# A change to a kernel

A Trainium2 kernel in raw Bass. Each change is traced through the code before it is run; then its result is given, and at the end why.

## The inputs

From the reference program:

~~~python
D_MODEL = 1024
BATCH = 1
SEQ = 256
DEPTH = 2
HEAD_DIM = 64
V_DIM = 2 * HEAD_DIM
ATTN_W = D_MODEL // 2
N_HEADS = ATTN_W // V_DIM
QK_W = N_HEADS * 2 * HEAD_DIM
CONV_W = D_MODEL // 2
CONV_K = 3
N_CONV_GROUPS = 8
D_FF = (((8 * D_MODEL) // 3 + 255) // 256) * 256
NUM_BUCKETS = 32
MAX_EXACT = NUM_BUCKETS // 2
MAX_DISTANCE = 128
Q_BLOCK = 128
NORM_EPS = 1e-6
SUBLN_EPS = 1e-5
COL_SIZES = (QK_W, QK_W, ATTN_W, CONV_W, CONV_W, CONV_W, D_MODEL, D_MODEL)
IN_COLS = sum(COL_SIZES)
kernel_name = "hybrid_diffattn_shortconv_macaron"
_drawn_inputs = setup_inputs
def setup_inputs(seed: int = 0) -> dict:
    key = jax.random.key(seed)
    ks = jax.random.split(key, 24)
    nrm = lambda k, shape, fan_in, s=1.0: jax.random.normal(k, shape, jnp.float32) * (s * fan_in ** -0.5)
    gain = lambda k, shape: 1.0 + 0.05 * jax.random.normal(k, shape, jnp.float32)
    return {
        "x": jax.random.normal(ks[0], (BATCH, SEQ, D_MODEL), jnp.float32),
        "norm_ffn1_g": gain(ks[1], (DEPTH, D_MODEL)),
        "ffn1_w_gate": nrm(ks[2], (DEPTH, D_MODEL, D_FF), D_MODEL),
        "ffn1_w_up": nrm(ks[3], (DEPTH, D_MODEL, D_FF), D_MODEL),
        "ffn1_w_down": nrm(ks[4], (DEPTH, D_FF, D_MODEL), D_FF),
        "norm_mix_g": gain(ks[5], (DEPTH, D_MODEL)),
        "w_in": nrm(ks[6], (DEPTH, D_MODEL, IN_COLS), D_MODEL),
        "lambda_q1": 0.1 * jax.random.normal(ks[7], (DEPTH, HEAD_DIM), jnp.float32),
        "lambda_k1": 0.1 * jax.random.normal(ks[8], (DEPTH, HEAD_DIM), jnp.float32),
        "lambda_q2": 0.1 * jax.random.normal(ks[9], (DEPTH, HEAD_DIM), jnp.float32),
        "lambda_k2": 0.1 * jax.random.normal(ks[10], (DEPTH, HEAD_DIM), jnp.float32),
        "subln_g": gain(ks[11], (DEPTH, V_DIM)),
        "rel_bias": 0.5 * jax.random.normal(ks[12], (NUM_BUCKETS, N_HEADS), jnp.float32),
        "conv_w": nrm(ks[13], (DEPTH, CONV_K, CONV_W), CONV_K),
        "w_branch_attn": nrm(ks[14], (DEPTH, ATTN_W, D_MODEL), ATTN_W),
        "w_branch_conv": nrm(ks[15], (DEPTH, CONV_W, D_MODEL), CONV_W),
        "w_out": nrm(ks[16], (DEPTH, D_MODEL, D_MODEL), D_MODEL),
        "norm_ffn2_g": gain(ks[17], (DEPTH, D_MODEL)),
        "ffn2_w_gate": nrm(ks[18], (DEPTH, D_MODEL, D_FF), D_MODEL),
        "ffn2_w_up": nrm(ks[19], (DEPTH, D_MODEL, D_FF), D_MODEL),
        "ffn2_w_down": nrm(ks[20], (DEPTH, D_FF, D_MODEL), D_FF),
        "final_g": gain(ks[21], (D_MODEL,)),
    }
def setup_inputs(seed=0):
    import zlib
    import numpy as np
    out = dict(_drawn_inputs(seed))
    spreads = {}
    factors = {'lambda_q2': 5.733}
    for name, (base, spread) in spreads.items():
        noise = np.random.default_rng([zlib.crc32(name.encode()), seed]).standard_normal(out[name].shape)
        drawn = base * np.exp(spread * noise) if base else spread * noise
        out[name] = __import__('jax').numpy.asarray(drawn.astype(out[name].dtype))
    for name, factor in factors.items():
        out[name] = (out[name] * factor).astype(out[name].dtype)
    return out
~~~

## The kernel

This version passes the check below. Parts that the changes do not touch are left out, as marked.

~~~python
import math
from contextlib import ExitStack, contextmanager
import numpy as np
import concourse.bass as bass
from concourse import mybir
F32 = mybir.dt.float32
F32R = mybir.dt.float32r
ACT = mybir.ActivationFunctionType
ALU = mybir.AluOpType
AX = mybir.AxisListType
P = 128
D_MODEL, SEQ, DEPTH = 1024, 256, 2
# ... lines 13 to 26 left out
KT = D_MODEL // P
# ... lines 28 to 30 left out
COLS = PAIR * P
UK = 4
RING = 4
# ... lines 34 to 41 left out
LAST_K = UK * COLS // HALF
# ... lines 43 to 47 left out
VK = UK * COLS // ATTN_W
# ... lines 49 to 53 left out
GK = UK * COLS // (2 * COLS)
GU_UNITS = KT // GK
# ... lines 56 to 94 left out
        before = {c: (c.fixed - first * step, c.moving) for c, step in per.items()}
# ... lines 96 to 102 left out
def wait(eng, *pairs):
    for _, value in pairs:
        if not isinstance(value, int):
            eng.compute_val(value)
    for sem, value in pairs:
        eng.wait_ge(sem, value)
def trunk(nc, x, norm_ffn1_g, ffn1_w_gate, ffn1_w_up, ffn1_w_down, norm_mix_g, w_in,
# ... lines 110 to 112 left out
    with ExitStack() as ctx:
# ... lines 114 to 119 left out
        raw = sb("raw", [RING, UK, COLS])
        w_hi = sb("w_hi", [RING, UK, COLS], F32R)
        w_lo = sb("w_lo", [RING, UK, COLS], F32R)
# ... lines 123 to 208 left out
        loaded = [sem(f"loaded{s}") for s in range(RING)]
# ... lines 210 to 213 left out
        hi_split = sem("hi_split")
# ... lines 215 to 222 left out
        x_new, squared, square_added, xg_ready, xm_hi, xm_lo = (sem(n) for n in (
            "x_new", "squared", "square_added", "xg_ready", "xm_hi", "xm_lo"))
# ... lines 225 to 254 left out
        lam_ready, hi_half = sem("lam_ready"), sem("hi_half")
# ... lines 256 to 270 left out
        def _(sp):
            split = Count(1)
            slot = [0]
            def load(src):
                s = slot[0] % RING
# ... lines 276 to 283 left out
                slot[0] += 1
            def by_rows(v, n):
                return v.rearrange("p (k h) n -> p k (h n)", k=n)
            def gate_up_unit(wg, wu, l, col, u):
                s = slot[0] % RING
                to = by_rows(raw[:, s, :, :], GK)
                halves = [rows(w, l)[:, u * GK:(u + 1) * GK, bass.ds(col, COLS)] for w in (wg, wu)]
# ... lines 291 to 296 left out
                slot[0] += 1
            def gate_up(wg, wu, l, first=None):
                for u in range(GU_UNITS):
# ... lines 300 to 302 left out
                with loop(sp, GU_ITERS, {split: GU_UNITS}, 1) as i:
                    for u in range(GU_UNITS):
# ... lines 305 to 318 left out
            def values(w, l):
                for k in range(0, KT, VK):
                    s = slot[0] % RING
                    wait(sp, (lo_split, split.now))
                    for n in range(VK):
                        sp.dma_start(by_rows(raw[:, s, :, :], VK)[:, n:n + 1, :], rows(w, l)[
                            :, k + n:k + n + 1, 2 * QK_W:2 * QK_W + ATTN_W]).then_inc(loaded[s], 16)
                    split.add()
                    slot[0] += 1
            def last_down(w, l):
                for c in range(2):
                    for k in range(0, FT, LAST_K):
                        s = slot[0] % RING
                        wait(sp, (lo_split, split.now))
                        for n in range(LAST_K):
                            sp.dma_start(by_rows(raw[:, s, :, :], LAST_K)[:, n:n + 1, :], rows(w, l)[
                                :, k + n:k + n + 1, cols_of(c)]).then_inc(loaded[s], 16)
                        split.add()
                        slot[0] += 1
# ... lines 338 to 453 left out
        def _(act):
# ... lines 455 to 466 left out
            slot = [0]
            units_done = Count(RING)
            def hi(tiles=UK):
                s = slot[0] % RING
                wait(act, (loaded[s], loads.now + 32), (used, split.now + 1))
                nc.scalar.copy(w_hi[:, s, 0:tiles, :], raw[:, s, 0:tiles, :]).then_inc(hi_split, 1)
                split.add()
                slot[0] += 1
                if slot[0] % RING == 0:
                    loads.add(32)
# ... lines 477 to 482 left out
            def moving_x(t, moving):
# ... lines 484 to 491 left out
                nc.scalar.copy(xm[:, at(t), 0:SEQ], xg[:, at(t), :]).then_inc(xm_hi, 1)
# ... lines 493 to 499 left out
            def two_sets(between=None):
                hi()
                hi()
                if between:
                    hi()
                copy_acc(3 if between else 2)
                if between:
                    between()
                hi()
                if not between:
                    hi()
                copy_acc(1 if between else 2)
# ... lines 512 to 557 left out
            def silu_of_set(*needs):
                units_done.add(GU_UNITS)
# ... lines 560 to 564 left out
            def first_gate_up():
                hi()
                hi()
                act.dma_start(onehot[0:NUM_BUCKETS, :], places).then_inc(places_loaded, 16)
                act.dma_start(table[0:NUM_BUCKETS, :], rel_bias).then_inc(table_loaded, 16)
                for p in range(XPAIRS):
                    act.wait_ge(xm_lo, p + 1)
                    nc.scalar.activation(squares[p][:, :, :].rearrange("p k n -> p (k n)"), turned_x[p],
                                         ACT.Square).then_inc(squared, 1)
                hi()
                for p in range(XPAIRS):
                    nc.scalar.copy(xt[:, at(p * PAIR), :].rearrange("p k n -> p (k n)"), turned_x[p]).then_inc(x_new, 1)
                hi()
            def places_rounded():
                act.wait_ge(places_loaded, 16)
                for n in range(2):
                    last = nc.scalar.copy(onehot_r[n * NUM_BUCKETS:(n + 1) * NUM_BUCKETS, :], onehot[0:NUM_BUCKETS, :])
                last.then_inc(onehot_ready, 1)
            def bias_copy():
                act.wait_ge(bias_spread, 1)
                for h in range(N_HEADS):
                    last = nc.scalar.copy(bias_rows[:, h, :], spread[h][:, 0:BIAS_LEN])
                last.then_inc(bias_copied, 1)
            def ffn(first=False, last=False):
                if first:
                    first_gate_up()
                else:
                    for _ in range(GU_UNITS):
                        hi()
                hi()
                norm_root()
                hi()
                silu_of_set((rstd_turned, norm.now))
                hi()
                hi()
                if first:
                    places_rounded()
                def gate_up(kt, b, moving):
                    hi()
                    hi()
                    silu_of_set()
                    hi()
                    hi()
                    rounded(kt, b, moving)
                gate_up(0, 0, False)
                per = {split: 2 * GU_UNITS, loads: 64, sets: 2, units_done: 2 * GU_UNITS, hidden: 2,
                       backs[0]: 16, backs[1]: 16}
                with loop(act, (GU_ITERS - 1) // 2, per, 1) as i:
                    for n in range(2):
                        gate_up(i * (2 * PAIR) + (n - 1) * PAIR, 1 - n, True)
                silu_of_set()
                if first:
                    bias_copy()
                rounded((GU_ITERS - 2) * PAIR, 1)
                if last:
                    last_down()
                    return
                done = 0
                for n, (i, k) in enumerate(DOWN_ORDER):
                    hi(down_tiles(n + LEAD))
                    if n + LEAD == DOWN_HID:
                        rounded((GU_ITERS - 1) * PAIR, 0)
                    if k == DOWN_UNITS - 1:
                        copy_acc(n + 1 - done)
                        moving_x(i * PAIR, False)
                        done = n + 1
            act.dma_start(gain_rows[0:KT, :], norm_ffn1_g[0].rearrange("(k p) -> k p", p=P)) \
                .then_inc(gain_loaded, 16)
            act.wait_ge(ones_ready, 2)
            have_table(ACT.Silu)
            def pair_hi(p):
                act.wait_ge(x_turned, p + 1)
                for k in range(PAIR):
                    last = nc.scalar.activation(xm[:, p * PAIR + k, 0:SEQ], turned_x[p][:, k * SEQ:(k + 1) * SEQ],
                                                ACT.Copy, scale=first_g[:, p * PAIR + k:p * PAIR + k + 1])
                last.then_inc(xm_hi, 1)
            squares = (square_sum, square, acc_lo[0], acc_lo[1])
            act.wait_ge(gain_ready, 1)
            pair_hi(0)
            act.wait_ge(loaded[0], 32)
            for half, done in ((slice(0, UK // 2), hi_half), (slice(UK // 2, UK), hi_split)):
# ... lines 646 to 655 stand in the diff
                ffn(l == 0)
                two_sets(norm_root)
                two_sets()
                for _ in range(4):
                    hi()
                wait(act, (rstd_turned, norm.now))
                units_done.add(4)
                for t, done in enumerate(((v_summed, layers.now + 1), (used, units_done.now))):
                    wait(act, done)
                    nc.scalar.activation(v_tok[:, t, :], acc[(sets.fixed + t) % ACCS][:, 0, :], ACT.Copy,
                                         scale=rstd_tok[:, t:t + 1]).then_inc(acc_summed, 1)
                sets.add(QT)
                have_table(ACT.Exp)
                if l == 0:
                    act.wait_ge(lam_summed, 1)
                    nc.scalar.activation(lam_exp[:, :, :], lam_sum[:, :].rearrange("p (s l) -> p s l", s=2),
                                         ACT.Exp).then_inc(lam_exped, 1)
                with loop(act, HEAD_ITERS, {split: 4, loads: 32, sets: 2, units_done: 4, head: 1}) as h:
                    head.add()
                    hi()
                    hi()
                    wait(act, (max_ready, head.now))
                    for t, (a, b) in enumerate(((SEQ, KEYS), (0, SEQ))):
                        for s in range(2):
                            last = nc.scalar.activation(expo[:, s, a:b], logits[:, s, a:b], ACT.Exp,
                                                        bias=neg_max[:, t, s:s + 1],
                                                        accum_out=row_sum[:, t, s:s + 1])
                    last.then_inc(exp_done, 1)
                    copy_acc(2)
                    hi()
                    hi()
                    copy_acc(2)
                    wait(act, (prob_turned, head.now))
                    nc.scalar.copy(prob_t[:, :], prob_t_ps).then_inc(prob_copied, 1)
                    wait(act, (pv_done, head.now))
                    act.reg_mov(spare, 0)
                    nc.scalar.copy(attn[:, bass.ds(h, 1)].rearrange("p o t d -> p (o t) d"),
                                   pv_ps).then_inc(pv_read, 1)
                layers.add()
                hi()
                hi()
                copy_acc(2)
                wait(act, (pv_read, head.now + 1))
                for h in range(N_HEADS):
                    for t in range(QT):
                        n = h * QT + t
                        last = nc.scalar.activation(part[:, n // 2, (n % 2) * V_DIM:(n % 2 + 1) * V_DIM],
                                                    attn[:, h, t, :], ACT.Square, accum_out=attn_sq[:, n:n + 1])
                last.then_inc(attn_squared, 1)
                hi()
                hi()
                copy_acc(2)
                hi()
                wait(act, (conv_in_ready, layers.now))
                for t in range(CONV_T):
                    tap = P_CONV + (CONV_K - 1) * CONV_T + t
                    last = nc.scalar.activation(conv[:, t, :], conv_in[:, t, :], ACT.Copy, scale=cur[:, tap:tap + 1])
                last.then_inc(conv_started, 1)
                wait(act, (attn_ms_ready, layers.now))
                nc.scalar.activation(attn_inv[:, :], attn_ms[:, :],
                                     ACT.Abs_reciprocal_sqrt).then_inc(attn_inv_ready, 1)
                hi()
                copy_acc(2)
                hi()
                wait(act, (attn_rstd_ready, layers.now))
                for h in range(N_HEADS):
                    for t in range(QT):
                        n = h * QT + t
                        last = nc.scalar.activation(attn[:, h, t, :], attn[:, h, t, :], ACT.Copy,
                                                    scale=attn_rstd[:, n:n + 1])
                last.then_inc(attn_scaled, 1)
                hi()
                copy_acc(2)
                hi()
                wait(act, (attn_turned, layers.now))
                for b in range(2):
                    last = nc.scalar.activation(
                        attn[:, 2 * b:2 * b + 2].rearrange("p h t d -> p (h t d)"), side[b], ACT.Copy,
                        scale=cur[:, P_SUBLN:P_SUBLN + 1])
                last.then_inc(attn_gained, 1)
                hi()
# ... lines 737 to 767 left out
        def _(dve):
# ... lines 769 to 781 left out
            slot = [0]
# ... lines 783 to 786 left out
            def lo(tiles=UK):
                s = slot[0] % RING
                wait(dve, (hi_split, split.now + 1))
                nc.vector.tensor_tensor(w_lo[:, s, 0:tiles, :], raw[:, s, 0:tiles, :], w_hi[:, s, 0:tiles, :],
                                        ALU.subtract).then_inc(lo_split, 1)
                split.add()
                slot[0] += 1
# ... lines 794 to 808 left out
            def moving_x(t, gains):
# ... lines 810 to 819 left out
                wait(dve, (xm_hi, pair.now))
                nc.vector.tensor_tensor(m_at[:, :, SEQ:2 * SEQ], g_at, m_at[:, :, 0:SEQ],
                                        ALU.subtract).then_inc(xm_lo, 1)
# ... lines 823 to 878 left out
            def last_down():
                stage = split.now - LEAD + RING
# ... lines 881 to 954 left out
            def ffn(g_next, new_layer=None, last=False, first=False):
                if first:
                    first_gate_up()
                else:
                    for _ in range(GU_UNITS):
# ... lines 960 to 978 left out
                per = {split: 2 * GU_UNITS, sets: 2, silus: 2, hidden: 2, written: 32 * QUARTERS, step: 0}
# ... lines 980 to 1007 left out
            dve.sem_inc(used, RING)
            dve.sem_inc(lo_split, RING)
# ... lines 1010 to 1015 left out
            def pair_lo(p):
                dve.wait_ge(xm_hi, p + 1)
# ... lines 1018 to 1023 left out
                last.then_inc(xm_lo, 1)
# ... lines 1025 to 1038 left out
            for l in range(DEPTH):
# ... lines 1040 to 1119 left out
                wait(dve, (attn_inv_ready, layers.now))
                refine(attn_rstd[:, :], attn_inv[:, :], attn_ms[:, :])
                dve.sem_inc(attn_rstd_ready, 1)
                lo()
                gate_pair(1, 0)
                wait(dve, (conv_started, layers.now))
                taps(0)
                lo()
                taps(1)
                lo()
                gate_pair(1, 1)
                nc.vector.tensor_tensor(conv, conv, conv_b, ALU.mult).then_inc(conv_ready, 1)
                lo()
                lo()
                gate_pair(2, 0)
                wait(dve, (attn_hi, layers.now))
                nc.vector.tensor_tensor(mix[:, 0:N_HEADS, SEQ:2 * SEQ],
                                        attn[:, :, :, :].rearrange("p h t d -> p h (t d)"),
                                        mix[:, 0:N_HEADS, 0:SEQ], ALU.subtract).then_inc(mix_lo, 1)
                lo()
                lo()
                wait(dve, (conv_hi, layers.now))
                nc.vector.tensor_tensor(mix[:, N_HEADS:, SEQ:2 * SEQ], conv, mix[:, N_HEADS:, 0:SEQ],
                                        ALU.subtract).then_inc(mix_lo, 1)
                gate_pair(2, 1)
                with loop(dve, BRANCH_ITERS, {split: 4, sets: 4, branch_pairs: 2, gated: 2}) as i:
                    before = split.now - LEAD + RING
                    for g in range(2):
                        gated.add()
                        for j in range(2):
                            lo()
                            n = 2 * g + j
                            g_at = gates[:, bass.ds(i * (2 * PAIR) + (g * KT + j * PAIR), PAIR), :]
                            p_at = part[:, j * PAIR:(j + 1) * PAIR, :]
                            dve.lower_ap(g_at)
                            if j == 0:
                                wait(dve, (gates_done, gated.now))
                            if g == 0:
                                wait(dve, (lo_split, split.now + RING))
                                take(p_at, merge_sets[n], g_at, ALU.mult, before + (n + 1))
                            else:
                                take(sums[j][:, :, :], merge_sets[n], g_at, ALU.mult, before + (n + 1))
                                taken()
                                nc.vector.tensor_tensor(p_at, p_at, sums[j][:, :, :],
                                                        ALU.add).then_inc(merged_ready, 1)
                    for j in range(2):
                        branch_pairs.add()
                        m_at = merged[:, bass.ds(i * (2 * PAIR) + j * PAIR, PAIR), :]
                        for ap in (m_at[:, :, 0:SEQ], m_at[:, :, SEQ:2 * SEQ]):
                            dve.lower_ap(ap)
                        wait(dve, (merged_hi, branch_pairs.now))
                        nc.vector.tensor_tensor(m_at[:, :, SEQ:2 * SEQ], part[:, j * PAIR:(j + 1) * PAIR, :],
                                                m_at[:, :, 0:SEQ], ALU.subtract).then_inc(merged_lo, 1)
                for i in range(OUT_ITERS):
                    before = split.now - LEAD + RING
                    for j in range(2):
                        for _ in range(2 if i else 3 - 2 * j):
                            lo()
                        t = (2 * i + j) * PAIR
                        x_at = xt[:, at(t), :]
                        take(x_at, acc[sets.fixed % ACCS], x_at, ALU.add,
                             before + (2 * (j + 1) if i else 3 + j))
                        taken()
                        dve.sem_inc(x_new, 1)
                        moving_x(t, cur[:, P_FFN2 + t:P_FFN2 + t + PAIR])
                join_squares()
                ffn(P_NEXT, last=l == DEPTH - 1)
        @block.tensor
        def _(pe):
            unit = Count()
            sets = Count()
            norm = Count()
            pairs = Count()
            hidden = Count()
            head = Count()
            layers = Count()
            mixes = Count()
            branch_pairs = Count()
            slot = [0]
            def by_rows(v, n):
# ... lines 1200 to 1219 stand in the diff
                        xh, _ = x_of(u * GK + k, t)
                        mm = nc.tensor.matmul(s[:, t, :], xh, wl[:, k], start=False, stop=(u, k) == (GU_UNITS - 1, GK - 1),
                                              skip_group_check=True)
                mm.then_inc(used, 1)
                unit.add()
                slot[0] += 1
            def gate_up_unit(s, u):
                r = slot[0] % RING
                wh, wl = by_rows(w_hi[:, r, :, :], GK), by_rows(w_lo[:, r, :, :], GK)
                wait(pe, (xm_lo, pairs.now - (XPAIRS - 1 - u)), (hi_split, unit.now + 1), (lo_split, unit.now + 1 + RING))
                for t in range(QT):
                    for k in range(GK):
                        xh, xl = x_of(u * GK + k, t)
                        nc.tensor.matmul(s[:, t, :], xh, wh[:, k], start=not u and not k, stop=False, skip_group_check=True)
                        nc.tensor.matmul(s[:, t, :], xl, wh[:, k], start=False, stop=False, skip_group_check=True)
                        mm = nc.tensor.matmul(s[:, t, :], xh, wl[:, k], start=False, stop=(u, k) == (GU_UNITS - 1, GK - 1),
                                              skip_group_check=True)
                mm.then_inc(used, 1)
                unit.add()
                slot[0] += 1
            def multiply(banks, x_tiles, first, last, *needs, halves=True):
                r = slot[0] % RING
                wait(pe, *needs, (hi_split, unit.now + 1), (lo_split, unit.now + 1 + RING))
                ends = len(x_tiles) - 1
                for k, x in enumerate(x_tiles):
                    for m in range(PAIR):
                        cols = slice(m * P, (m + 1) * P)
                        if halves:
                            nc.tensor.matmul(banks[:, m, :], w_hi[:, r, k, cols], x[:, 0:2 * SEQ],
                                             start=first and k == 0, stop=False, skip_group_check=True)
                        else:
                            for at_x in (0, SEQ):
                                nc.tensor.matmul(banks[:, m, 0:SEQ], w_hi[:, r, k, cols], x[:, at_x:at_x + SEQ],
                                                 start=first and k == 0 and at_x == 0, stop=False,
                                                 skip_group_check=True)
                    for m in range(PAIR):
                        cols = slice(m * P, (m + 1) * P)
                        mm = nc.tensor.matmul(banks[:, m, 0:SEQ], w_lo[:, r, k, cols], x[:, 0:SEQ],
                                              start=False, stop=last and k == ends, skip_group_check=True)
                mm.then_inc(used, 1)
                unit.add()
                slot[0] += 1
            def new_set(banks=None, ahead=ACCS):
                banks = acc[sets.fixed % ACCS] if banks is None else banks
                sets.add()
                wait(pe, (acc_summed, sets.now + ACCS - ahead))
                return banks
            def two_sets(tiles, made, count, in_turn=False, between=None, halves=True):
                banks = [None, None]
                order = [(j, n) for n in range(2) for j in range(2)] if in_turn else \
                    [(j, n) for j in range(2) for n in range(2)]
                for j, n in order:
                    if n == 0:
                        banks[j] = new_set()
                    if between and (j, n) == (1, 1):
                        between()
                    multiply(banks[j], [tiles[:, n * UK + k, :] for k in range(UK)], n == 0, n == 1,
                             (made, count.now - (1 - n) * UK // PAIR), halves=halves)
            def mean_square(kept=XPAIRS):
                wait(pe, (square_joined, norm.now + 1), (x_new, kept))
                nc.tensor.matmul(msq_ps, mean_ones[:, :], square_one[:, :], start=True,
                                 stop=True).then_inc(msq_summed, 1)
# ... lines 1282 to 1291 stand in the diff
                    gate_up_unit(s, u)
            def normed_sets(iterations):
                two_sets(xm, xm_lo, pairs, True, mean_square)
                with loop(pe, iterations, {unit: 4, sets: 2}, 1):
                    two_sets(xm, xm_lo, pairs)
            def last_down():
                wait(pe, (x_new, pairs.now), (msq_ready, norm.now))
                for t in range(QT):
                    for c in range(2):
                        for k in range(KT // 2):
                            mm = nc.tensor.transpose(back_ps[t][c][:, k * P:(k + 1) * P],
                                                     xt[:, c * KT // 2 + k, t * P:(t + 1) * P], ident[:, :])
                        mm.then_inc(x_back, 1)
                def three(bank, r, u, t, width=slice(0, HALF), apart=False):
                    for k in range(LAST_K):
                        kt = u * LAST_K + k
                        wh, wl = (w[:, r, :, :].rearrange("p (k h) n -> p k (h n)", k=LAST_K)[:, k, width]
                                  for w in (w_hi, w_lo))
                        xh, xl = (hm[:, kt, a + t * P:a + (t + 1) * P] for a in (0, SEQ))
                        nc.tensor.matmul(bank, xh, wh, start=not k if apart else kt == 0, stop=False,
                                         skip_group_check=True)
                        nc.tensor.matmul(bank, xl, wh, start=False, stop=False, skip_group_check=True)
                        mm = nc.tensor.matmul(bank, xh, wl, start=False, stop=kt == FT - 1, skip_group_check=True)
                    return mm
                s = None
                for c in range(2):
                    first, s = s, new_set()
                    apart = RING if c else 0
                    for u in range(LAST_UNITS):
                        r = slot[0] % RING
                        wait(pe, (hid_lo, hidden.now - (FT - (u + 1) * LAST_K) // PAIR), (hi_split, unit.now + 1),
                             (lo_split, unit.now + 1 + RING))
                        mm = three(s[:, 0, :], r, u, 0)
                        if u < LAST_UNITS - apart:
                            three(s[:, 1, :], r, u, 1).then_inc(used, 1)
                        unit.add()
                        slot[0] += 1
                    if apart:
                        mm.then_inc(last_block, 1)
                        for u in range(LAST_UNITS - apart, LAST_UNITS - 1):
                            three(s[:, 1, :], (slot[0] + u - LAST_UNITS) % RING, u, 1)
                        u, r = LAST_UNITS - 1, (slot[0] - 1) % RING
                        three(s[:, 1, 0:LAST_COLS], r, u, 1, slice(0, LAST_COLS)).then_inc(last_block, 1)
                        wait(pe, (y_ready, QT))
                        three(first[:, 1, 0:LAST_COLS], r, u, 1, slice(LAST_COLS, HALF), True).then_inc(last_block, 1)
            def ffn(first=False, last=False):
                if first:
                    first_gate_up()
                else:
                    gate_up()
                    mean_square()
                s = new_set()
                for u in range(GU_UNITS):
                    gate_up_unit(s, u)
                    if first and not u:
                        mean_square(1)
                gate_up()
                with loop(pe, (GU_ITERS - 1) // 2, {unit: 2 * GU_UNITS, sets: 2}, 1):
                    gate_up()
                    gate_up()
                if first:
                    pe.wait_ge(table_ready, 1)
                    pe.wait_ge(onehot_ready, 1)
                    for h in range(N_HEADS):
                        mm = nc.tensor.matmul(spread[h][:, 0:BIAS_LEN], table_r[0:2 * NUM_BUCKETS, h, :],
                                              onehot_r[0:2 * NUM_BUCKETS, :], start=True, stop=True)
                    mm.then_inc(bias_spread, 1)
                hidden.add(GU_ITERS)
                if last:
                    last_down()
                    return
                banks = {}
                for j, n in DOWN_ORDER:
                    if n == 0:
                        banks[j] = new_set()
                    tiles = range(n * UK, min((n + 1) * UK, FT))
                    multiply(banks[j], [hm[:, k, :] for k in tiles], n == 0, n == DOWN_UNITS - 1,
                             (hid_lo, hidden.now - (FT - 1 - tiles[-1]) // PAIR))
                pairs.add(XPAIRS)
            def warm(n):
                for _ in range(n):
                    nc.tensor.matmul(warm_ps, mean_ones[:, :], mean_ones[:, :], start=True, stop=True)
            def turn_pairs(*pairs_at):
                for b in pairs_at:
                    pe.wait_ge((x_first, x_loaded[0], x_loaded[1], x_loaded[1])[b], 16)
                    for k in range(2):
                        for t in range(QT):
                            col = (k * QT + t) * P
                            kt = 2 * b + k
                            mm = nc.tensor.transpose(turned_x[b][:, col:col + P], x_tok[:, t, kt * P:(kt + 1) * P],
                                                     ident[:, :])
                    mm.then_inc(x_turned, 1)
# ... lines 1384 to 1388 left out
            turn_pairs(0)
            warm(WARM_MORE)
            pairs.add(XPAIRS)
            for l in range(DEPTH):
# ... lines 1393 to 1400 left out
                def values():
                    banks = [new_set()[:, 0, :], None]
                    for u in range(KT // VK):
                        r = slot[0] % RING
                        wait(pe, (hi_split, unit.now + 1), (lo_split, unit.now + 1 + RING))
                        for t in range(QT):
                            if banks[t] is None:
                                banks[t] = new_set()[:, 0, :]
                            for k in range(VK):
                                wh, wl = (w[:, r, :, :].rearrange("p (k h) n -> p k (h n)", k=VK)[:, k]
                                          for w in (w_hi, w_lo))
                                kt = u * VK + k
                                xh, xl = (xm[:, kt, a + t * P:a + (t + 1) * P] for a in (0, SEQ))
                                ends = (u, k) == (KT // VK - 1, VK - 1)
                                nc.tensor.matmul(banks[t], xh, wh, start=kt == 0, stop=False, skip_group_check=True)
                                nc.tensor.matmul(banks[t], xl, wh, start=False, stop=False, skip_group_check=True)
                                mm = nc.tensor.matmul(banks[t], xh, wl, start=False, stop=ends,
                                                      skip_group_check=True)
# ... lines 1419 to 1422 left out
                        slot[0] += 1
# ... lines 1424 to 1489 left out
~~~

## The check

Each version is built for the chip and then run in the instruction-level simulator with its race detector on. The run must end, and the outputs must be finite and agree with the reference within bounds. A version can fail by a data race, a semaphore race, a deadlock, NaN or inf, wrong values, a read of memory that it has not written, or a refusal by the build. The simulator fills memory that was never written with NaN and refuses most reads of bytes that still belong to an earlier tile. The race detector takes semaphore waits and drains, with what follows from them, as order. Queue order serves between TensorE's matmuls and transposes, except in the row-tile case below; on another engine it does not order a compute instruction's write after an earlier compute instruction's read, whatever the distance. It also counts as data races, when nothing orders them, two engines on one PSUM bank and 32-partition quadrant, reads included; two matmuls from different row tiles of one tiling mode into one bank and quadrant; and two Pool instructions in which different Q7 cores both read or both write the same 16 partitions, the cores being counted from each operand's start partition. A wait on an engine's compute instruction covers its earlier compute instructions. Most reads of SBUF or PSUM bytes last written under another tensor's name are refused, padding included.

## Change 1, to the kernel above

~~~diff
--- before.py
+++ after.py
@@ -646,10 +646,10 @@
                 nc.scalar.copy(w_hi[:, 0, half, :], raw[:, 0, half, :]).then_inc(done, 1)
             split.add()
             slot[0] += 1
+            hi()
             pair_hi(1)
             hi()
             pair_hi(2)
-            hi()
             pair_hi(3)
             pair.add(XPAIRS)
             for l in range(DEPTH):
@@ -1200,20 +1200,18 @@
                 return v.rearrange("p (k h) n -> p k (h n)", k=n)
             def x_of(kt, t):
                 return (xm[:, kt, a + t * P:a + (t + 1) * P] for a in (0, SEQ))
-            def gate_up_in_two(s, u, between=None):
-                r = slot[0] % RING
-                wh, wl = by_rows(w_hi[:, r, :, :], GK), by_rows(w_lo[:, r, :, :], GK)
-                if u:
-                    wait(pe, (xm_lo, u + 1), (hi_split, u + 1))
+            def first_products(s, u, lo_x):
+                wh = by_rows(w_hi[:, u, :, :], GK)
                 for k in range(GK):
-                    if not u:
-                        wait(pe, (xm_lo, 1), (hi_split, 1) if k else (hi_half, 1))
+                    if lo_x:
+                        pe.wait_ge(xm_lo, u + 1)
+                    else:
+                        wait(pe, (xm_hi, u + 1), (hi_split, u + 1) if u or k else (hi_half, 1))
                     for t in range(QT):
-                        xh, xl = x_of(u * GK + k, t)
-                        nc.tensor.matmul(s[:, t, :], xh, wh[:, k], start=not u and not k, stop=False, skip_group_check=True)
-                        nc.tensor.matmul(s[:, t, :], xl, wh[:, k], start=False, stop=False, skip_group_check=True)
-                if between:
-                    between()
+                        nc.tensor.matmul(s[:, t, :], tuple(x_of(u * GK + k, t))[lo_x], wh[:, k],
+                                         start=not u and not k and not lo_x, stop=False, skip_group_check=True)
+            def first_remainders(s, u):
+                wl = by_rows(w_lo[:, u, :, :], GK)
                 wait(pe, (lo_split, u + 1 + RING))
                 for t in range(QT):
                     for k in range(GK):
@@ -1282,10 +1280,14 @@
                 norm.add()
             def first_gate_up():
                 s = new_set()
-                gate_up_in_two(s, 0, lambda: turn_pairs(1))
-                gate_up_in_two(s, 1, lambda: turn_pairs(2, 3))
-                gate_up_in_two(s, 2)
-                gate_up_in_two(s, 3)
+                for u in range(GU_UNITS):
+                    first_products(s, u, 0)
+                    first_products(s, u, 1)
+                    if u == 0:
+                        turn_pairs(1)
+                    if u == 1:
+                        turn_pairs(2, 3)
+                    first_remainders(s, u)
             def gate_up():
                 s = new_set()
                 for u in range(GU_UNITS):
~~~

### Trace

1. Hunks in order.
 - ACT prologue: the `hi()` for slot 1 moves ahead of `pair_hi(1)`, and the `hi()` for slot 2 now stands between `pair_hi(1)` and `pair_hi(2)`. Touches `raw`, `w_hi`, `loaded`, `used`, `hi_split`, `x_turned`, `xm_hi`.
 - PE: `gate_up_in_two` becomes `first_products(s, u, lo_x)` plus `first_remainders(s, u)`. Touches `xm`, `w_hi`, `w_lo`, accumulator set 0, and waits on `xm_hi`, `xm_lo`, `hi_split`, `hi_half`, `lo_split`.
 - PE `first_gate_up`: a loop over `GU_UNITS` calls both product passes, `turn_pairs`, then the remainders.

2. Constants: `KT` = 8, `COLS` = 2·128 = 256, `GK` = 4·256/512 = 2, `GU_UNITS` = 4, `RING` = 4. The loop makes four trips, as the four old calls did. The slot was `slot[0] % RING`, which is 0, 1, 2, 3 here, so using `u` directly names the same slots. The tail `mm.then_inc(used, 1)`, `unit.add()`, `slot[0] += 1` stays in `first_remainders`, so `used`, `unit` and `slot` each advance by four.

3. ACT counts. Old order: slot 0, pair 1, slot 1, pair 2, slot 2, pair 3. New order: slot 0, slot 1, pair 1, slot 2, pair 2, pair 3. Two `hi()` calls remain, so `split`, `slot[0]` = 3 and `loads` leave the prologue unchanged. The next `hi()`, in `first_gate_up`, still takes slot 3.

4. Can an earlier `hi()` block ACT? Slot 1 waits on `loaded[1]` at 32 and on `used` at 2; slot 2 waits on `loaded[2]` and `used` at 3. DVE gives `dve.sem_inc(used, RING)`, so 4 is there without any PE work. The SP loads wait on `lo_split`, which starts with `dve.sem_inc(lo_split, RING)`: the first four slots need 1 to 4. Neither wait needs `pair_hi(1)` or later. The special first branch of `gate_up` on SP, lines 300 to 302, is left out and is not judged.

5. PE trip u = 0. `first_products(s, 0, 0)`, k = 0: waits for `xm_hi` ≥ 1 and `hi_half` ≥ 1. `by_rows` with n = 2 makes k = 0 cover ring tiles 0 and 1, exactly `slice(0, UK // 2)` of the first half copy. For k = 1 the wait is `hi_split` ≥ 1, from the second half copy. The x tiles are kt = 0 and 1, which `pair_hi(0)` writes, with the increment on its last activation. That increment covers the first activation as well, since a wait on a compute instruction covers its engine's earlier compute instructions.

6. The second pass, `lo_x` = 1, has only `pe.wait_ge(xm_lo, u + 1)`. Does it lose the wait on `w_hi`? No: the first pass on the same PE stream has already passed both `hi_half` and `hi_split`, and nothing rewrites slot 0 before `used` reaches 5, which comes from the remainders of unit 0. `tuple(x_of(...))[lo_x]` gives offset 0 for 0 and offset `SEQ` for 1, the lo part that `pair_lo` finishes before `xm_lo`.

7. Trips u = 1, 2, 3. For k = 0 the expression `if u or k` selects `(hi_split, u + 1)`: values 2, 3, 4. `xm_hi` is required at 2, 3, 4. Pair p holds tiles 2p and 2p + 1, and unit u reads tiles 2u and 2u + 1, so the counts fit. `xm_hi` is raised by ACT alone in `pair_hi` here, and `hi_split` by ACT alone, so no other engine's increment can meet these waits.

8. Accumulation. Each `s[:, t, :]` takes 2·256 = 512 fp32 columns, one 2 KiB bank. The Trainium skill's PSUM page says a starting matmul clears the written bits of the whole bank on the quadrants touched. Is there a second start in a bank? `start=not u and not k and not lo_x` is true for u = 0, k = 0, `lo_x` = 0, once for t = 0 and once for t = 1, which are different banks. The lo pass has start false and adds. The stop remains on the final remainder. The terms are hi·hi, lo·hi and hi·lo for every tile, each once; only the order of the fp32 additions changes.

9. Deadlock across engines.
 - u = 0 reaches `turn_pairs(1)` after `xm_hi` 1, `hi_split` 1 and `xm_lo` 1. The old code needed `xm_lo` 1 and `hi_split` 1 too, and `xm_lo` 1 already implied `xm_hi` 1 through `dve.wait_ge(xm_hi, p + 1)`.
 - `x_turned` 2 frees `pair_hi(1)`, then `xm_hi` 2. PE unit 1 needs `hi_split` 2, now produced before `pair_hi(1)`, and `xm_lo` 2.
 - `turn_pairs(2, 3)` follows the products of unit 1 and precedes its remainders, as before. It gives `x_turned` 3 and 4. `pair_hi(2)` has slot 2 in front of it, which needs nothing from those turns.
 - Unit 2 waits for `xm_hi` 3 and `hi_split` 3; both are ahead in the ACT stream. Unit 3 waits for `hi_split` 4, from the first `hi()` of ACT's `first_gate_up`, needing `used` 4, which is the initial credit.
 DVE's interleaving of `pair_lo` and `lo()` is partly left out. Every `hi_split` count now comes no later in the ACT stream relative to `xm_hi`. The relative delay of `xm_hi` 2 and 3 rests only on loads and initial credits, so no cycle appears in printed lines.

10. A subtler hazard: the old code finished `xm_lo` u + 1, and so DVE's reads of `turned_x[u]`, before any product wrote `s`. Now hi products overlap DVE reading `turned_x[u]`. Could set 0 share a bank with a `turned_x`? ACT's `first_gate_up` squares and copies `turned_x[p]` after a `hi()` on slot 0 that needs `used` ≥ 5, after unit 0 has already written both banks of set 0. Those reads would get sums instead of x if the banks were shared. The passing kernel's values therefore rule out the overlap.

11. Does the overlap race in SBUF? DVE's pair step writes what `xm_lo` announces while PE reads only columns 0 to `SEQ` of `xm`. PE's lo reads stand behind `xm_lo`. The middle of `pair_lo` is left out; the printed protocol has it subtract the hi half, as `moving_x` does.

12. Remainders: `wait(pe, (lo_split, u + 1 + RING))` is kept at 5, 6, 7, 8, in front of `w_lo[:, u]`. `wl` is defined there, and `s` and `u` are parameters. `turn_pairs` is defined later in the PE body but before `first_gate_up` is called. The matmul operand kinds are the same as before: `xm` stationary, `w_hi` moving, F32R.

13. Weighing: the riskiest new access is the hi product reading `xm` before `xm_lo`. It is closed by `(xm_hi, u + 1)` with the increment on the last activation of `pair_hi`, and the weights by `hi_half` or `hi_split`. No printed line yields a race, a cycle or a lost term. The forecast is a pass, with small doubt from the unprinted DVE prologue and SP first loads.

Verdict before the run: it passes the check (chance of passing: 90 in 100).

### Result

The version passed the check. It also gave the right result on a Trainium2 chip.

## Why change 1 passed

A near version deadlocked:

~~~text
DeadlockException: Deadlock detected!
simulate(): machine quiescent with 6 timeline(s) still parked — deadlock:
  The program has branches, so an instruction said to be still to come may never run.
  Core 0: ACT is stuck at I-3005 (EventSemaphore, just before kernel.py:472): loaded2 (Sem102) is 3040 and must be >= 3072. Everything found on this core that adds to it has run; SP I-895 (DMACopy, kernel.py:334) is the last in program order.
  Core 0: DVE is stuck at I-4958 (TensorTensor, kernel.py:910): y_squared (Sem160) is 2 and must be >= 3. ACT I-3008 (Activation, kernel.py:530) would add 1, but comes 2 instructions after I-3005, where ACT is stuck; 2 more instructions would add to it.
[cut]
~~~

From that version to this one:

~~~diff
--- before.py
+++ after.py
@@ -647,10 +647,9 @@
             split.add()
             slot[0] += 1
+            hi()
             pair_hi(1)
             hi()
             pair_hi(2)
-            hi()
             pair_hi(3)
-            hi()
             pair.add(XPAIRS)
             for l in range(DEPTH):
~~~

The place most easily broken is the count of `hi()` calls in the ACT prologue. Each call takes one ring slot and waits for 32 more on `loaded[s]`, so ACT must split exactly as many units as SP loads. After the hand-written slot 0, this version has two calls: one before `pair_hi(1)` and one before `pair_hi(2)`. The kernel before the change also had two, and the four in `first_gate_up` follow as before.

The near version kept `hi()` after `pair_hi(1)`, `pair_hi(2)` and `pair_hi(3)`, which makes three. Its message fits one surplus: `loaded2` is 3040 = 95 · 32, ACT needs 3072 = 96 · 32, and everything that adds to it has run. DVE's stop on `y_squared` lies behind the stuck ACT. The rule comes from the code and the message: a wait whose count is not yet reached needs an increment somebody still has to make.

On PE, the hi products may now start before `xm_lo`, because `wait(pe, (xm_hi, u + 1), (hi_split, u + 1) if u or k else (hi_half, 1))` covers both operands. `pe.wait_ge(xm_lo, u + 1)` covers the lo part of x, and `lo_split` still covers `w_lo`.

The trace in hindsight. The forecast was right. Step 3 decided it: two `hi()` calls remain, so `slot[0]` is 3, exactly what the near version gets wrong. Steps 5 to 7 close the operand waits and step 8 finds one start per bank.

Step 10 is false in "before any product wrote `s`". That held for u = 0 only; unit 0's products had written `s` before the old wait for `xm_lo` 2. Its argument that set 0 cannot share a bank with `turned_x` stands.

Steps 4, 9 and 11 rest partly on left-out SP and DVE lines. Step 12's F32R for `xm` is a guess, since its declaration is not printed. The pass settles the doubts about the DVE prologue and SP's first loads for the simulator, and the stated chip run gave the right result.

To carry over. When calls that each consume one ring slot are moved between other work, count them before and after against the producer's loads; one extra call may deadlock only at the last units, far from the edit.
